# A change to a kernel

A Trainium2 kernel in raw Bass. Each change is traced through the code before it is run; then its result is given, and at the end why.

## The inputs

From the reference program:

~~~python
D_MODEL = 1024
BATCH = 1
SEQ = 128
DEPTH = 2
DEC_BATCH = 1
DEC_SEQ = 256
PAST_LEN = 128
GRID_W = 64
BLOCK_Q = 128
ROPE_BASE = 10000.0
EPS = 1e-6
N_BRANCH = 4
BRANCH_WIDTH = D_MODEL // 2
A_HEAD_DIM = 64
A_HEADS = BRANCH_WIDTH // A_HEAD_DIM
A_KV_HEADS = 2
B_GROUPS = 4
B_GROUP_DIM = BRANCH_WIDTH // B_GROUPS
B_CHUNK = 128
C_HEADS = 4
C_HEAD_DIM = BRANCH_WIDTH // C_HEADS
C_CHUNK = 128
D_HEADS = 4
D_VDIM = BRANCH_WIDTH // D_HEADS
D_HALF_DIM = D_VDIM // 2
PEER_HEADS = 8
PEER_NKEYS = 128
PEER_EXPERTS = PEER_NKEYS * PEER_NKEYS
PEER_QDIM = 256
PEER_TOPK = 16
PEER_BLOCK = 128
ALPHA = (2 * DEPTH) ** 0.25
BETA = (8 * DEPTH) ** -0.25
IN_WIDTH = sum(IN_SPLITS)
IN_SPLIT_POINTS = tuple(int(p) for p in np.cumsum(IN_SPLITS)[:-1])
kernel_name = 'hybrid_flow_backbone_step'
F32 = jnp.float32
~~~

The reference program's inputs, by name, type and shape:

~~~text
x_prompt: float32 [1, 128, 1024]
x_sample: float32 [1, 256, 1024]
cache_a_k: float32 [1, 2, 128, 2, 64]
cache_a_v: float32 [1, 2, 128, 2, 64]
cache_d_k: float32 [1, 2, 128, 4, 2, 64]
cache_d_v: float32 [1, 2, 128, 4, 128]
state_c_C: float32 [1, 2, 2, 4, 128, 128]
state_c_n: float32 [1, 2, 2, 4, 128]
state_c_m: float32 [1, 2, 2, 4]
c: float32 [1, 1024]
c_ctx: float32 [1024]
w_mod: float32 [2, 1024, 6144]
b_mod: float32 [2, 6144]
w_in: float32 [2, 1024, 9488]
attn_qk_gain: float32 [2, 2, 64]
gmlp_ws: float32 [2, 4, 128, 128]
gmlp_b: float32 [2, 4, 128]
mlstm_gate_bias: float32 [2, 2, 2, 4]
mlstm_gn: float32 [2, 4, 128]
diff_lambda: float32 [2, 4, 64]
diff_gn: float32 [2, 4, 128]
w_branch: float32 [2, 4, 512, 1024]
w_out: float32 [2, 1024, 1024]
ln_g: float32 [2, 2, 1024]
ln_b: float32 [2, 2, 1024]
peer_wq: float32 [2, 1024, 2048]
peer_keys: float32 [2, 8, 2, 128, 128]
peer_u: float32 [2, 16384, 1024]
peer_v: float32 [2, 16384, 1024]
~~~

## The kernel

This version passes the check below. Parts that the changes do not touch are left out, as marked.

~~~python
import math
from contextlib import ExitStack
import concourse.bass as bass
from concourse import mybir
DM = 1024
DEPTH = 2
P = 128
TILES = 3
T = TILES * P
KC = DM // P
BW = DM // 2
AH, AG, AD = 8, 2, 64
CH, CD = 4, 128
DH, DD, DV = 4, 64, 128
# ... lines 15 to 17 left out
PH, PKEYS, PTOP, PQ = 8, 128, 16, 128
EXPERTS = PKEYS * PKEYS
PICKS = PH * PTOP
# ... lines 21 to 44 left out
MERGE_ORDER = (0, 3, 1, 2)
MERGES = [(n, j) for n in MERGE_ORDER for j in range(KC)]
GAP = 2
C_FILL = [MERGES[GAP * g:GAP * (g + 1)] for g in range(2 * len(C_UNITS))]
LAST_MERGES = MERGES[GAP * 2 * len(C_UNITS):]
# ... lines 50 to 58 stand in the diff
    return out
def tensor_jobs():
    out = mod_jobs(0)
    for l in range(DEPTH):
        out += [("xT", l, t, hf) for t in range(TILES) for hf in range(2)]
# ... lines 64 to 66 left out
        for i in range(len(A_UNITS) + LAG_V):
# ... lines 68 to 71 left out
            if i >= LAG_V and (i - LAG_V) % AH == 0:
                out.append(("oA", l, (i - LAG_V) // AH))
# ... lines 74 to 107 left out
        out += [("out", l, hf, t) for hf in range(2) for t in range(TILES)]
        for t in range(TILES):
            out += [("x2T", l, t, 0), ("x2T", l, t, 1)]
        for t in range(TILES):
# ... lines 112 to 122 stand in the diff
    for j in jobs:
        if j[0] in HELD:
            b = HELD[j[0]][held % 2]
# ... lines 126 to 131 left out
    return out
N_PARAMS = 16
# ... lines 134 to 140 stand in the diff
            out += [(("wg", l, n, 0), ("gate", l, n, 3)), (("wb", l, n), ("br", l, n, 7)),
                    (("wg", l, n, 1), ("gate", l, n, 7))]
        out += [(("out", l, hf), ("out", l, hf, TILES - 1)) for hf in range(2)]
# ... lines 144 to 150 stand in the diff
          mlstm_gn, diff_lambda, diff_gn, w_branch, w_out, ln_g, ln_b, peer_wq, peer_keys, peer_u,
          peer_v, consts, y_prompt, y_sample, new_a_k, new_a_v, new_d_k, new_d_v, new_c_C, new_c_n,
          new_c_m):
    f32, u32 = mybir.dt.float32, mybir.dt.uint32
    ALU, ACT, X = mybir.AluOpType, mybir.ActivationFunctionType, mybir.AxisListType.X
    ctx = ExitStack()
    with ctx:
# ... lines 158 to 160 left out
        def sem(name):
            if name not in named:
                named[name] = ctx.enter_context(nc.semaphore(name))
            return named[name]
        x = sb("x", TILES * DM).rearrange("p (t d) -> p t d", t=TILES)
        hT = sb("hT", KC * T).rearrange("p (c t) -> p c t", c=KC)
        ring = sb("ring", RING * SLOT_W).rearrange("p (s n) -> p s n", s=RING)
        work = sb("work", 3076)
        cst = sb("cst", 1024 + 32)
        pars = sb("pars", 1180)
        states = sb("states", 2 * 2 * CH * (CD + 1))
        small = sb("small", 512)
# ... lines 173 to 197 left out
        merged = arena[:, d_at:d_at + KC * T].rearrange("p (c t) -> p c t", c=KC)
# ... lines 199 to 204 left out
        qTp = take(16 * T).rearrange("p (b t) -> p b t", b=16)
        keysT = take(16 * P).rearrange("p (b k) -> p b k", b=16)
        S = take(16 * PKEYS).rearrange("p (b k) -> p b k", b=16)
        cand = take(2048)
# ... lines 209 to 214 stand in the diff
        diag = work[:, 0:512].rearrange("p (h s) -> p h s", h=CH)
        kws = diag
        Mx = work[:, 512:1024].rearrange("p (h s) -> p h s", h=CH)
        Wc = work[:, 1024:1536].rearrange("p (h s) -> p h s", h=CH)
        WT = work[:, 1536:2048].rearrange("p (h s) -> p h s", h=CH)
        ND = work[:, 2048:2048 + CH * (CD + 1)].rearrange("p (h e) -> p h e", h=CH)
        tmp = work[:, 2564:2564 + 512]
        kd_flat = kTD.rearrange("p g k -> p (g k)")
        sg = kd_flat[:, 0:2 * T].rearrange("p (s k) -> p s k", s=2)
# ... lines 224 to 230 stand in the diff
        rope_cs = cst[:, 768:1024].rearrange("p (a t d) -> p a t d", a=2, t=2)
        iota16 = cst[:, 1024:1040]
# ... lines 233 to 242 left out
        c_state = states[:, 0:2 * SW].rearrange("p (a h e) -> p a h e", a=2, h=CH)
        c_new = states[:, 2 * SW:4 * SW].rearrange("p (a h e) -> p a h e", a=2, h=CH)
        modcol = small[:, 0:128].rearrange("p (l a c n) -> p l a c n", l=DEPTH, a=4, c=KC)
        silu_c = small[:, 128:144].rearrange("p (c n) -> p c n", c=KC)
# ... lines 247 to 264 left out
        idx_slot = sb("idx_slot", 2 * SLOTS, u32).rearrange("p (a s) -> p a s", a=2)
# ... lines 266 to 269 left out
        tops = states[:, 0:256].rearrange("p (b k) -> p b k", b=16)
        ixs_u = states[:, 256:512].bitcast(u32).rearrange("p (b k) -> p b k", b=16)
        ixs_f = states[:, 512:768].rearrange("p (b k) -> p b k", b=16)
        best = states[:, 768:896].rearrange("p (h k) -> p h k", h=PH)
        pos = states[:, 896:1024].bitcast(u32).rearrange("p (h k) -> p h k", h=PH)
        pos_p = states[:, 1024:1152].bitcast(u32).rearrange("p (h k) -> p h k", h=PH)
# ... lines 276 to 284 stand in the diff
        turn = turns(jobs)
        filled = [sem(f"bank{i}_filled") for i in range(8)]
        emptied = [sem(f"bank{i}_emptied") for i in range(8)]
        loads = weight_loads()
        load_at = {key: i for i, (key, _) in enumerate(loads)}
        slot_loaded = [sem(f"weights{i}_loaded") for i in range(RING)]
        def wait_filled(eng, *job):
            b, k = turn[job]
            eng.wait_ge(filled[b], k + 1)
            return bank[b]
        def wait_emptied(eng, *job):
            b, k = turn[job]
            eng.wait_ge(emptied[b], k + 1)
        def empties(eng, ins, *job):
            b, k = turn[job]
            ins.then_inc(emptied[b], 1)
            eng.wait_ge(emptied[b], k + 1)
        def slot(eng, *key):
            i = load_at[key]
            if eng is not None:
                eng.wait_ge(slot_loaded[i % RING], 16 * (i // RING + 1))
            return ring[:, i % RING, :]
        def n_of(l, t):
            return l * TILES + t
        block = ctx.enter_context(nc.Block())
        @block.sync
        def _(sp):
# ... lines 312 to 314 left out
            def load(key):
                i = load_at[key]
                if i >= RING:
                    wait_filled(sp, *loads[i - RING][1])
                dst = ring[:, i % RING, :]
                kind, l = key[0], key[1]
# ... lines 321 to 330 stand in the diff
                    _, s, w = BLOCKS[key[2]]
                    sp.dma_start(dst[:, 0:KC * w].rearrange("p (c n) -> p c n", c=KC),
                                 w_in[l, :, s:s + w].rearrange("(c p) n -> p c n", p=P))\
                      .then_inc(slot_loaded[i % RING], 16)
                    return
                elif kind == "wg":
                    s = C_GATES + key[2] * DM + key[3] * 512
                    src = w_in[l, :, s:s + 512]
                elif kind == "wb":
                    sp.dma_start(dst.rearrange("p (c n) -> p c n", c=4),
                                 w_branch[l, key[2]].rearrange("(c p) n -> p c n", p=P))\
                      .then_inc(slot_loaded[i % RING], 16)
                    return
                elif kind == "out":
                    src = w_out[l, :, key[2] * 512:(key[2] + 1) * 512]
                elif kind == "q":
                    src = peer_wq[l, :, key[2] * 512:(key[2] + 1) * 512]
                else:
                    sp.dma_start(dst[:, 0:16 * PQ].rearrange("p (b d) -> p b d", b=16),
                                 peer_keys[l].rearrange("h a k d -> k (h a) d")).then_inc(slot_loaded[i % RING], 16)
                    return
                sp.dma_start(dst.rearrange("p (c n) -> p c n", c=KC), src.rearrange("(c p) n -> p c n", p=P))\
                  .then_inc(slot_loaded[i % RING], 16)
# ... lines 354 to 360 stand in the diff
                    load(("proj", l, b))
                if l:
                    sp.wait_ge(sem("x_final"), n_of(l - 1, TILES - 1) + 1)
                pl = sem("params_loaded")
                sp.dma_start(gains, attn_qk_gain[l].rearrange("a d -> (a d)").partition_broadcast(P)).then_inc(pl, 16)
                sp.dma_start(cg_bias, mlstm_gate_bias[l].rearrange("a b h -> (a b h)").partition_broadcast(P)).then_inc(pl, 16)
                sp.dma_start(lam_v, diff_lambda[l].rearrange("a d -> (a d)").partition_broadcast(P)
                             .rearrange("p (a b d) -> p a b d", a=2, b=2)).then_inc(pl, 16)
                sp.dma_start(gn, mlstm_gn[l].rearrange("h d -> (h d)").partition_broadcast(P)).then_inc(pl, 16)
                sp.dma_start(dgn, diff_gn[l].rearrange("h d -> (h d)").partition_broadcast(P)).then_inc(pl, 16)
# ... lines 371 to 375 left out
                sp.dma_start(m_lat.rearrange("p a h -> p (a h)"),
                             state_c_m[0, l].rearrange("a h -> (a h)").partition_broadcast(P)).then_inc(pl, 16)
# ... lines 378 to 383 left out
                for b in range(RING, len(BLOCKS)):
                    load(("proj", l, b))
                for n in MERGE_ORDER:
                    load(("wg", l, n, 0))
# ... lines 388 to 394 stand in the diff
                sp.dma_start(gl1[:, 2, :], ln_g[l, 0].partition_broadcast(P)).then_inc(g1, 16)
                sp.dma_start(gl1[:, 3, :], ln_b[l, 0].partition_broadcast(P)).then_inc(g1, 16)
                for hf in range(2):
                    load(("out", l, hf))
# ... lines 399 to 415 stand in the diff
                sp.wait_ge(sem("x_final"), n_of(DEPTH - 1, t) + 1)
                sp.dma_start(y_sample[0, (t - 1) * P:t * P, :], x[:, t, :]).then_inc(sem("y_stored"), 16)
            sp.wait_ge(sem("y_stored"), 48)
        @block.tensor
        def _(pe):
            at = [0]
            def begin(*job):
                assert jobs[at[0]] == job, (jobs[at[0]], job)
                at[0] += 1
                b, k = turn[job]
                if k:
                    pe.wait_ge(emptied[b], k)
                return bank[b]
            def done(ins, *job):
                ins.then_inc(filled[turn[job][0]], 1)
            def transposes(job, srcs):
                out = begin(*job)
# ... lines 433 to 444 stand in the diff
                        wait_emptied(pe, "mod", l, j)
                        for i in range(4):
                            last = pe.matmul(out[:, 2 * i:2 * i + 2], m_stage[:, j % 2, i * P:(i + 1) * P],
                                             ident[0:2, 0:2], start=True, stop=True)
                        done(last, "mcol", l, j)
            pe.wait_ge(sem("consts_loaded"), 16)
            pe.wait_ge(sem("silu_ready"), 1)
            modulation(0)
            for l in range(DEPTH):
                if l == 0:
                    pe.wait_ge(sem("x_loaded"), 32)
                for t in range(TILES):
                    if l:
                        pe.wait_ge(sem("x_final"), n_of(l - 1, t) + 1)
                    for hf in range(2):
                        transposes(("xT", l, t, hf), [x[:, t, (4 * hf + i) * P:(4 * hf + i + 1) * P] for i in range(4)])
# ... lines 461 to 494 left out
                for t in range(TILES):
                    pe.wait_ge(sem("qa_ready"), n_of(l, t) + 1)
# ... lines 497 to 505 left out
                for i in range(n_a + LAG_V):
                    if i < n_a:
                        t, h = A_UNITS[i]
                        k0, nk = KEY_SLOTS[t][0] * P, len(KEY_SLOTS[t]) * P
                        half = slice(64 * (h % 2), 64 * (h % 2) + 64)
# ... lines 511 to 532 left out
                for t in range(TILES):
                    pe.wait_ge(sem("qd_ready"), n_of(l, t) + 1)
# ... lines 535 to 542 left out
                for i in range(n_d + LAG_V):
                    if i < n_d:
                        t, h = D_UNITS[i]
                        k0, nk = KEY_SLOTS[t][0] * P, len(KEY_SLOTS[t]) * P
                        for j in range(2):
                            half = slice(64 * j, 64 * j + 64)
# ... lines 549 to 572 left out
                for t in range(TILES):
                    pe.wait_ge(sem("vn_ready"), n_of(l, t) + 1)
# ... lines 575 to 657 left out
                for t in range(TILES):
                    pe.wait_ge(sem("x_mid"), n_of(l, t) + 1)
                    for hf in range(2):
                        transposes(("x2T", l, t, hf), [x[:, t, (4 * hf + i) * P:(4 * hf + i + 1) * P] for i in range(4)])
                for t in range(TILES):
                    for hf in range(2):
                        wait_emptied(pe, "x2T", l, t, hf)
                        transposes(("h2", l, t, hf), [hT[:, 4 * hf + i, t * P:(t + 1) * P] for i in range(4)])
                for j in range(2 * PH):
                    wq = slot(pe, "q", l, j // 4).rearrange("p (c n) -> p c n", c=KC)
                    out = begin("q", l, j)
                    for k in range(KC):
                        last = pe.matmul(out[:, 0:T], wq[:, k, (j % 4) * P:(j % 4 + 1) * P], hT[:, k, :],
                                         start=k == 0, stop=k == KC - 1)
# ... lines 672 to 677 left out
                for j in range(2 * PH):
                    wait_emptied(pe, "q", l, j)
                for t in range(TILES):
                    for i in range(4):
                        out = begin("sc", l, t, i)
                        for k in range(4):
# ... lines 684 to 691 stand in the diff
            steps = [0]
            def step(ins):
                ins.then_inc(sem("act_steps"), 1)
                steps[0] += 1
                act.wait_ge(sem("act_steps"), steps[0])
            def copy_out(job, dst, width=512, scale=None):
                src = wait_filled(act, *job)[:, 0:width]
                if len(dst.shape) == 3:
                    src = src.rearrange("p (a b) -> p a b", a=dst.shape[1])
                if scale is None:
# ... lines 702 to 709 stand in the diff
                    job = ("proj", l, b, t)
                    if name == "cg":
                        copy_out(job, cg[:, t, :], 16)
                    elif name == "ck":
                        copy_out(job, ck[:, t, :], 512, CD ** -0.5)
                    elif name == "cv":
                        copy_out(job, cv[:, t, :, 0:CD])
                    elif name == "co":
                        src = wait_filled(act, *job)
                        empties(act, act.activation(co[:, t, :], src, ACT.Sigmoid), *job)
                    else:
                        copy_out(job, {"aq": aq, "akv": akv, "dq": dq, "dk": dk, "dv": dv, "bu": bu,
                                       "bv": bv, "cq": cq}[name][:, t, :], w)
                def merge(n, j):
# ... lines 724 to 727 left out
                    empties(act, act.activation(sg[:, j % 2, :], src[:, 0:T], ACT.Sigmoid), "gate", l, n, j)
# ... lines 729 to 731 left out
                copy_out(("wsT", l), wsT)
                for t in range(TILES):
# ... lines 734 to 739 stand in the diff
                    nk = len(KEY_SLOTS[t]) * P
                    if i >= 6:
                        wait_filled(act, "pTA", l, i - 6)
                    act.wait_ge(sem("a_negmax"), l * n_a + i + 1)
                    src = wait_filled(act, "sA", l, i)
                    step(act.activation(pr[:, i % 6, 0:nk], src[:, 0:nk], ACT.Exp, bias=negm[:, i:i + 1],
                                        scale=AD ** -0.5, accum_out=sums[:, i:i + 1]))
                    act.sem_inc(emptied[turn["sA", l, i][0]], 1)
# ... lines 748 to 752 left out
                for t in range(TILES):
                    copy_out(("qTD", l, t), qTD[:, :, t * P:(t + 1) * P])
# ... lines 755 to 760 left out
                for i in range(n_d + LAG_T):
                    if i < n_d:
# ... lines 763 to 768 left out
                        for j in range(2):
                            act.wait_ge(sem("d_negmax"), 2 * (l * n_d + i) + j + 1)
                            src = wait_filled(act, "sD", l, i, j)
                            step(act.activation(pr[:, (2 * i + j) % 6, 0:nk], src[:, 0:nk], ACT.Exp,
                                                bias=negm[:, 2 * i + j:2 * i + j + 1], scale=DD ** -0.5,
                                                accum_out=sums[:, 2 * i + j:2 * i + j + 1]))
                            act.sem_inc(emptied[turn["sD", l, i, j][0]], 1)
# ... lines 776 to 802 left out
                for u, (t, a) in enumerate(C_UNITS):
# ... lines 804 to 818 left out
                    for p2 in range(2):
                        src = wait_filled(act, "num", l, u, p2).rearrange("p (h e) -> p h e", h=2)[:, :, 0:CD + 1]
                        empties(act, act.copy(ND[:, 2 * p2:2 * p2 + 2, :], src), "num", l, u, p2)
                    for n, j in C_FILL[2 * u + 1]:
                        merge(n, j)
                for t in range(TILES):
                    copy_out(("yT", l, 2, t), yT[2][:, :, t * P:(t + 1) * P])
# ... lines 826 to 828 left out
                for t in range(TILES):
                    for hf in range(2):
                        copy_out(("h2", l, t, hf), h2[:, t, hf * 512:(hf + 1) * 512])
                for j in range(2 * PH):
                    copy_out(("q", l, j), qTp[:, j, :], T)
                for i in range(4):
# ... lines 835 to 847 stand in the diff
        @block.vector
        def _(v):
            steps = [0]
            def step(ins):
                ins.then_inc(sem("vec_steps"), 1)
                steps[0] += 1
                v.wait_ge(sem("vec_steps"), steps[0])
# ... lines 855 to 859 left out
            def bc(ap, shape, axis):
                return ap.unsqueeze(axis).to_broadcast(shape)
            def rope(src, n, t):
# ... lines 863 to 870 left out
                step(v.tensor_tensor(s3, s3, bc(rope_cs[:, 0, t, :], [P, n, 64], 1), ALU.mult))
                step(v.tensor_tensor(src, src, tmp[:, 0:n * 64], ALU.add))
            def rms_heads(src, n, d):
                s3 = src.rearrange("p (n d) -> p n d", n=n)
                step(v.tensor_tensor(tmp[:, 0:n * d], src, src, ALU.mult))
                step(v.tensor_reduce(ms[:, 0:n], tmp[:, 0:n * d].rearrange("p (n d) -> p n d", n=n), X, ALU.add))
                step(v.tensor_scalar(ms[:, 0:n], ms[:, 0:n], 1.0 / d, EPS, ALU.mult, ALU.add))
                inv_sqrt(n)
                step(v.tensor_tensor(s3, s3, bc(rs[:, 0:n], [P, n, d], 2), ALU.mult))
            def modulate(job, l, t, hf, which):
                src = wait_filled(v, *job)
                cond = 0 if t == 0 else 1
                for i in range(4):
                    k = 4 * hf + i
                    last = v.tensor_scalar(hT[:, k, t * P:(t + 1) * P], src[:, i * P:(i + 1) * P],
# ... lines 886 to 909 stand in the diff
                step(last)
                step(v.bn_aggr(aggr[:, 0, :], stats[:, 0:2, :].rearrange("p a s -> p (a s)")))
                step(v.tensor_scalar(ms[:, 0:1], aggr[:, 0, 1:2], EPS, None, ALU.add))
                inv_sqrt(1)
                step(v.tensor_scalar(xt, xt, aggr[:, 0, 0:1], rs[:, 0:1], ALU.subtract, ALU.mult))
                step(v.tensor_tensor(xt, xt, lg, ALU.mult))
                step(v.tensor_tensor(xt, xt, lb, ALU.add))
            v.memset(small[:, 468:472], 0.0)
# ... lines 918 to 924 stand in the diff
                    for hf in range(2):
                        modulate(("xT", l, t, hf), l, t, hf, 0)
# ... lines 927 to 930 left out
                step(v.tensor_reduce(lam_e, tmp[:, 0:128].rearrange("p (a d) -> p a d", a=2), X, ALU.add))
                v.sem_inc(sem("lam_sums"), 1)
                for t in range(TILES):
# ... lines 934 to 936 left out
                    step(v.tensor_tensor(q3, q3, bc(gains[:, 0, :], [P, AH, AD], 1), ALU.mult))
# ... lines 938 to 1018 left out
                        empties(v, v.tensor_copy(yD[:, t, :], bank[turn["oD", l, t][0]]), "oD", l, t)
# ... lines 1020 to 1066 left out
                def merge(n, j):
                    wait_emptied(v, "gate", l, n, j)
                    src = wait_filled(v, "br", l, n, j)[:, 0:T]
                    dst = merged[:, j, :] if n == MERGE_ORDER[0] else prod
# ... lines 1071 to 1080 left out
                for u, (t, a) in enumerate(C_UNITS):
# ... lines 1082 to 1097 left out
                    if u in C_UPDATES:
                        dst = m_lat[:, a, :] if t else m_out[:, a, :]
# ... lines 1100 to 1173 left out
                for hf in range(2):
                    cols = slice(hf * 512, (hf + 1) * 512)
                    for t in range(TILES):
                        src = wait_filled(v, "out", l, hf, t)
                        empties(v, v.tensor_tensor(z, src, gl1[:, 0 if t == 0 else 1, cols], ALU.mult),
                                "out", l, hf, t)
                        step(v.scalar_tensor_tensor(out=x[:, t, cols], in0=x[:, t, cols], scalar=ALPHA, in1=z,
                                                    op0=ALU.mult, op1=ALU.add))
                        v.sem_inc(sem("x_mixed"), 1)
                for t in range(TILES):
                    layer_norm(x[:, t, :], gl1[:, 2, :], gl1[:, 3, :])
                    v.sem_inc(sem("x_mid"), 1)
                for t in range(TILES):
# ... lines 1187 to 1193 stand in the diff
                    r3 = rep.rearrange("p (b k) -> p b k", b=16)
                    for b in range(16):
                        last = v.max(tops[:, b, 0:8], S[:, b, :])
                    step(last)
                    for b in range(16):
                        v.max_index(ixs_u[:, b, 0:8], tops[:, b, 0:8], S[:, b, :])
                        last = v.match_replace(r3[:, b, :], tops[:, b, 0:8], S[:, b, :], -3.0e38)
                    step(last)
                    v.sem_inc(sem("scores_used"), 1)
# ... lines 1203 to 1225 left out
                    for h in range(PH):
                        last = v.max_index(pos[:, h, 8:16], best[:, h, 8:16], q3[:, h, :])
                    step(last)
                    r4 = rep.rearrange("p (h a b) -> p h a b", h=PH, a=PTOP)
                    x4 = ixs_f.rearrange("p (h a) k -> p h a k", a=2)
                    for a, dst in ((0, e_a), (1, e_b)):
# ... lines 1232 to 1236 left out
                        step(v.tensor_tensor(r4, bc(pos_f, [P, PH, PTOP, PTOP], 3),
                                             iota16.unsqueeze(1).unsqueeze(1).to_broadcast([P, PH, PTOP, PTOP]),
                                             ALU.is_equal))
# ... lines 1240 to 1246 stand in the diff
                    v.sem_inc(sem("gate_args"), 1)
                    v.wait_ge(sem("gate_exps"), n + 1)
# ... lines 1249 to 1254 stand in the diff
                    with v.Fori(0, ROUNDS // 2) as k:
                        for half in range(2):
                            c8 = k * 2 + half
                            for j in range(SLOTS):
                                v.wait_ge(sem(f"row{j}_loaded"), (c8 + (2 * n * ROUNDS + 1)) * 16)
                                v.tensor_tensor_reduce(out=rows[:, j, :], in0=rows[:, j, :], in1=h2[:, t, :],
                                                       scale=1.0, scalar=0.0, op0=ALU.mult, op1=ALU.add,
                                                       accum_out=dots[:, half, j:j + 1])\
                                 .then_inc(sem("rows_free"), 1)
                            v.wait_ge(sem("rows_free"), c8 * SLOTS + (used0 + 2 * SLOTS))
                            v.tensor_copy(act_a[:, bass.ds(c8 * SLOTS, SLOTS)], dots[:, half, :])\
# ... lines 1266 to 1280 stand in the diff
                                                       in1=acc, op0=ALU.mult, op1=ALU.add)\
                                 .then_inc(sem("rows_free"), 1)
                                v.wait_ge(sem("rows_free"), c8 * SLOTS + (used0 + PICKS + SLOTS + j + 1))
                    v.wait_ge(sem("gl2_loaded"), 16 * (4 * l + (3 if t == 0 else 4)))
                    step(v.tensor_tensor(acc, acc, gl2[:, 0, :], ALU.mult))
                    step(v.scalar_tensor_tensor(out=x[:, t, :], in0=x[:, t, :], scalar=ALPHA, in1=acc,
# ... lines 1287 to 1294 stand in the diff
            def powers(count):
                for _ in range(count):
# ... lines 1297 to 1314 stand in the diff
                wait_emptied(g, "proj", l, BLK["akv"], 0)
                kv = sem("kv_stored")
# ... lines 1317 to 1322 left out
                powers(2 * TILES)
# ... lines 1324 to 1328 left out
                with nc.allow_non_contiguous_dma("one column of the states"):
                    for a in range(2):
                        g.dma_start(new_c_n[0, l, a].rearrange("h d -> d h"), c_new[:, a, :, CD]).then_inc(st, 16)
                g.dma_start(new_c_m[0, l].rearrange("a h -> (a h)").unsqueeze(0),
                            m_out[0:1].rearrange("p a h -> p (a h)")).then_inc(st, 16)
                powers(TILES)
                powers(TILES)
                for t in range(TILES):
                    n = n_of(l, t)
                    g.wait_ge(sem("idx_ready"), n + 1)
# ... lines 1339 to 1362 stand in the diff
        "state_c_m", "c", "c_ctx", "w_mod", "b_mod", "w_in", "attn_qk_gain", "gmlp_ws", "gmlp_b",
        "mlstm_gate_bias", "mlstm_gn", "diff_lambda", "diff_gn", "w_branch", "w_out", "ln_g", "ln_b",
        "peer_wq", "peer_keys", "peer_u", "peer_v"]
_OUTS = [(1, P, DM), (1, 2 * P, DM), (1, DEPTH, P, AG, AD), (1, DEPTH, P, AG, AD), (1, DEPTH, P, DH, 2, DD),
         (1, DEPTH, P, DH, DV), (1, DEPTH, 2, CH, CD, CD), (1, DEPTH, 2, CH, CD), (1, DEPTH, 2, CH)]
# ... lines 1368 to 1406 left out
~~~

## The check

Each version is built for the chip and then run in the instruction-level simulator with its race detector on. The run must end, and the outputs must be finite and agree with the reference within bounds. A version can fail by a data race, a semaphore race, a deadlock, NaN or inf, wrong values, a read of memory that it has not written, or a refusal by the build. The simulator fills memory that was never written with NaN and refuses most reads of bytes that still belong to an earlier tile.

## Change 1, to the kernel above

~~~diff
--- before.py
+++ after.py
@@ -50,9 +50,13 @@
 assert [n for n, _ in LAST_MERGES] == [2] * KC
 SLOTS = 8
 ROUNDS = PICKS // SLOTS
-def mod_jobs(l):
+MODS = 12
+EARLY_MODS = 4
+PE_ROUNDS = 4
+PE_PICKS = PE_ROUNDS * SLOTS
+def mod_jobs(l, first=0, last=MODS):
     out = []
-    for j in range(12):
+    for j in range(first, last):
         out.append(("mod", l, j))
         if j // 2 in (0, 1, 3, 4):
             out.append(("mcol", l, j))
@@ -112,11 +116,16 @@
             out += [("h2", l, t, 0), ("h2", l, t, 1)]
         out += [("q", l, j) for j in range(2 * PH)]
         out += [("kT", l, i) for i in range(4)]
-        out += [("sc", l, t, i) for t in range(TILES) for i in range(4)]
+        out += [("sc", l, 0, i) for i in range(4)]
         if l + 1 < DEPTH:
-            out += mod_jobs(l + 1)
+            out += mod_jobs(l + 1, 0, EARLY_MODS)
+        out += [("sc", l, 1, i) for i in range(4)]
+        if l + 1 < DEPTH:
+            out += mod_jobs(l + 1, EARLY_MODS)
+        out += [("sc", l, 2, i) for i in range(4)]
+        out += [("vsum", l, t, hf) for t in range(TILES - 1) for hf in range(2)]
     return out
-HELD = {"oA": (6, 7), "oD": (6, 7)}
+HELD = {"oA": (6, 7), "oD": (6, 7), "vsum": (6, 7)}
 BANKS = 6
 def turns(jobs):
     used, out, i, held = [0] * 8, {}, 0, 0
@@ -134,7 +143,7 @@
 RING = 3
 SLOT_W = KC * 512
 def weight_loads():
-    out = [(("mod", 0, j), ("mod", 0, j)) for j in range(12)]
+    out = [(("mod", 0, j), ("mod", 0, j)) for j in range(MODS)]
     for l in range(DEPTH):
         out += [(("proj", l, b), ("proj", l, b, TILES - 1)) for b in range(len(BLOCKS))]
         for n in MERGE_ORDER:
@@ -144,7 +153,7 @@
         out += [(("q", l, c), ("q", l, 4 * c + 3)) for c in range(4)]
         out += [(("keys", l), ("kT", l, 3))]
         if l + 1 < DEPTH:
-            out += [(("mod", l + 1, j), ("mod", l + 1, j)) for j in range(12)]
+            out += [(("mod", l + 1, j), ("mod", l + 1, j)) for j in range(MODS)]
     return out
 def build(nc, x_prompt, x_sample, cache_a_k, cache_a_v, cache_d_k, cache_d_v, state_c_C, state_c_n,
           state_c_m, c, c_ctx, w_mod, b_mod, w_in, attn_qk_gain, gmlp_ws, gmlp_b, mlstm_gate_bias,
@@ -209,6 +218,7 @@
         rep = take(2048)
         rows = take(SLOTS * DM).rearrange("p (s d) -> p s d", s=SLOTS)
         acc = take(DM)
+        spread_w = qTp.rearrange("p b t -> p (b t)")[:, 0:PE_PICKS * P].rearrange("p (k q) -> p k q", k=PE_PICKS)
         gl2 = hT.rearrange("p c t -> p (c t)").rearrange("p (a d) -> p a d", a=3)
         pr = work[:, 0:6 * 384].rearrange("p (s k) -> p s k", s=6)
         pt = work[:, 6 * 384:8 * 384].rearrange("p (s k) -> p s k", s=2)
@@ -224,7 +234,7 @@
         prod = kd_flat[:, 2 * T:3 * T]
         z = work[:, 0:512]
         m_stage = work[0:2, 0:1024].rearrange("p (s n) -> p s n", s=2)
-        b_stage = work[0:2, 1024:2048].rearrange("p (s n) -> p s n", s=2)
+        b_stage = work[0:1, 1024:2048].rearrange("p (s n) -> p s n", s=2)
         ident, ones = cst[:, 0:128], cst[:, 128:256]
         tri = cst[:, 256:512].rearrange("p (a t) -> p a t", a=2)
         negmask = cst[:, 512:768].rearrange("p (a t) -> p a t", a=2)
@@ -276,9 +286,9 @@
         pos_f = states[:, 1152:1280].rearrange("p (h k) -> p h k", h=PH)
         e_a = states[:, 1280:1408].rearrange("p (h k) -> p h k", h=PH)
         e_b = states[:, 1408:1536].rearrange("p (h k) -> p h k", h=PH)
-        idx = states[:, 1536:1664].bitcast(u32)
-        act_a = states[:, 1664:1792]
-        coef = states[:, 1792:1920]
+        idx = states[:, 1536:1792].bitcast(u32).rearrange("p (a k) -> p a k", a=2)
+        act_a = states[:, 1792:1920]
+        coef = states[:, 1920:2048]
         bank = [ctx.enter_context(nc.psum_tensor(f"bank{i}", [P, 512], f32))[:, :] for i in range(8)]
         mod_dram = nc.dram_tensor("mod_rows", (DEPTH, 2, 6 * DM), f32, kind="Internal").ap()
         jobs = tensor_jobs()
@@ -321,10 +331,10 @@
                 if kind == "mod":
                     j = key[2]
                     if j >= 2 or l:
-                        wait_emptied(sp, "mod", *((l, j - 2) if j >= 2 else (l - 1, 10 + j)))
+                        wait_filled(sp, "mod", *((l, j - 2) if j >= 2 else (l - 1, MODS - 2 + j)))
                     if l and j == 0:
                         sp.wait_ge(sem("x_mixed"), 2 * TILES * l)
-                    sp.dma_start(b_stage[:, j % 2, :], b_mod[l, j * 512:(j + 1) * 512].partition_broadcast(2))\
+                    sp.dma_start(b_stage[:, j % 2, :], b_mod[l, j * 512:(j + 1) * 512].unsqueeze(0))\
                       .then_inc(sem(f"b_mod{j % 2}_loaded"), 16)
                     src = w_mod[l, :, j * 512:(j + 1) * 512]
                 elif kind == "proj":
@@ -354,7 +364,7 @@
             with nc.allow_non_contiguous_dma("columns of small vectors"):
                 sp.dma_start(cond_raw[:, :, 0], c_ctx.rearrange("(c p) -> p c", p=P)).then_inc(sem("cond_loaded"), 16)
                 sp.dma_start(cond_raw[:, :, 1], c[0].rearrange("(c p) -> p c", p=P)).then_inc(sem("cond_loaded"), 16)
-            for j in range(12):
+            for j in range(MODS):
                 load(("mod", 0, j))
             for l in range(DEPTH):
                 for b in range(RING):
@@ -388,7 +398,8 @@
                     load(("wb", l, n))
                     load(("wg", l, n, 1))
                 wait_filled(sp, "yT", l, 2, TILES - 1)
-                sp.wait_ge(sem("mod_stored"), 16 * 12 * (l + 1))
+                for i in range(2):
+                    sp.wait_ge(sem(f"mod_stored{i}"), 16 * MODS // 2 * (l + 1))
                 g1 = sem("gl1_loaded")
                 for n in range(2):
                     sp.dma_start(gl1[:, n, :], mod_dram[l, n, 2 * DM:3 * DM].partition_broadcast(P)).then_inc(g1, 16)
@@ -399,17 +410,20 @@
                 for k in range(4):
                     load(("q", l, k))
                 load(("keys", l))
+                if l + 1 < DEPTH:
+                    for j in range(RING):
+                        load(("mod", l + 1, j))
                 wait_filled(sp, "q", l, 2 * PH - 1)
                 wait_filled(sp, "h2", l, TILES - 1, 1)
                 g2 = sem("gl2_loaded")
                 sp.dma_start(gl2[:, 0, :], mod_dram[l, 0, 5 * DM:6 * DM].partition_broadcast(P)).then_inc(g2, 16)
                 sp.dma_start(gl2[:, 1, :], ln_g[l, 1].partition_broadcast(P)).then_inc(g2, 16)
                 sp.dma_start(gl2[:, 2, :], ln_b[l, 1].partition_broadcast(P)).then_inc(g2, 16)
+                if l + 1 < DEPTH:
+                    for j in range(RING, MODS):
+                        load(("mod", l + 1, j))
                 sp.wait_ge(sem("x_final"), n_of(l, 0) + 1)
                 sp.dma_start(gl2[:, 0, :], mod_dram[l, 1, 5 * DM:6 * DM].partition_broadcast(P)).then_inc(g2, 16)
-                if l + 1 < DEPTH:
-                    for j in range(12):
-                        load(("mod", l + 1, j))
             sp.wait_ge(sem("x_final"), n_of(DEPTH - 1, 0) + 1)
             sp.dma_start(y_prompt[0], x[:, 0, :]).then_inc(sem("y_stored"), 16)
             for t in (1, 2):
@@ -433,12 +447,14 @@
                 for i, s in enumerate(srcs):
                     last = pe.transpose(out[:, i * P:(i + 1) * P], s, ident)
                 done(last, *job)
-            def modulation(l):
-                for j in range(12):
+            def modulation(l, first=0, last_j=MODS):
+                for j in range(first, last_j):
                     out = begin("mod", l, j)
+                    pe.wait_ge(sem(f"b_mod{j % 2}_loaded"), 16 * (MODS // 2 * l + j // 2 + 1))
+                    pe.matmul(out[0:2, :], ones[0:1, 0:2], b_stage[:, j % 2, :], start=True, stop=False)
                     w = slot(pe, "mod", l, j).rearrange("p (c n) -> p c n", c=KC)
                     for k in range(KC):
-                        last = pe.matmul(out[0:2, :], silu_c[:, k, :], w[:, k, :], start=k == 0, stop=k == KC - 1)
+                        last = pe.matmul(out[0:2, :], silu_c[:, k, :], w[:, k, :], start=False, stop=k == KC - 1)
                     done(last, "mod", l, j)
                     if j // 2 in (0, 1, 3, 4):
                         out = begin("mcol", l, j)
@@ -684,8 +700,22 @@
                             last = pe.matmul(out[:, k * P:(k + 1) * P], qTp[:, 4 * i + k, t * P:(t + 1) * P],
                                              keysT[:, 4 * i + k, :], start=True, stop=True)
                         done(last, "sc", l, t, i)
-                if l + 1 < DEPTH:
-                    modulation(l + 1)
+                    if l + 1 < DEPTH and t < 2:
+                        modulation(l + 1, *((0, EARLY_MODS) if t == 0 else (EARLY_MODS, MODS)))
+                for t in range(TILES - 1):
+                    n = n_of(l, t)
+                    out = [begin("vsum", l, t, hf) for hf in range(2)]
+                    pe.wait_ge(sem("weights_spread"), l * (TILES - 1) + t + 1)
+                    for c8 in range(PE_ROUNDS):
+                        for j in range(SLOTS):
+                            i = c8 * SLOTS + j
+                            pe.wait_ge(sem(f"row{j}_loaded"), (2 * n * ROUNDS + ROUNDS + c8 + 1) * 16)
+                            for hf in range(2):
+                                last = pe.matmul(out[hf], spread_w[:, i, :], rows[:, j, hf * 512:(hf + 1) * 512],
+                                                 start=i == 0, stop=i == PE_PICKS - 1)
+                            last.then_inc(sem("rows_free"), 1)
+                    pe.wait_ge(sem("rows_free"), (2 * n + 1) * PICKS + SLOTS + PE_PICKS)
+                    pe.sem_inc(sem("v_summed"), 1)
             assert at[0] == len(jobs)
         @block.scalar
         def _(act):
@@ -702,8 +732,31 @@
                     empties(act, act.copy(dst, src), *job)
                 else:
                     empties(act, act.mul(dst, src, scale), *job)
+            def modulation(l, first=0, last_j=MODS):
+                if l and first == 0:
+                    act.wait_ge(sem("x_mixed"), 2 * TILES * l)
+                for j in range(first, last_j):
+                    src = wait_filled(act, "mod", l, j)
+                    if j >= 2 or l:
+                        act.wait_ge(sem(f"mod_stored{j % 2}"), 16 * (MODS // 2 * l + j // 2))
+                        jj, ll = (j - 2, l) if j >= 2 else (MODS - 2 + j, l - 1)
+                        if jj // 2 in (0, 1, 3, 4):
+                            wait_filled(act, "mcol", ll, jj)
+                    empties(act, act.copy(m_stage[:, j % 2, :], src[0:2, :]), "mod", l, j)
+                    act.dma_start(mod_dram[l, :, j * 512:(j + 1) * 512], m_stage[:, j % 2, :])\
+                       .then_inc(sem(f"mod_stored{j % 2}"), 16)
+                    if j // 2 in (0, 1, 3, 4):
+                        src = wait_filled(act, "mcol", l, j)
+                        a = {0: 0, 1: 1, 3: 2, 4: 3}[j // 2]
+                        dst = modcol[:, l, a, 4 * (j % 2):4 * (j % 2) + 4, :].rearrange("p c n -> p (c n)")
+                        if a % 2:
+                            last = act.activation(dst, src[:, 0:8], ACT.Identity, bias=1.0)
+                        else:
+                            last = act.copy(dst, src[:, 0:8])
+                        empties(act, last, "mcol", l, j)
             act.wait_ge(sem("cond_loaded"), 32)
             act.activation(silu_c, cond_raw, ACT.Sigmoid).then_inc(sem("cond_sigmoid"), 1)
+            modulation(0)
             for l in range(DEPTH):
                 def project(b, t):
                     name, _, w = BLOCKS[b]
@@ -734,6 +787,8 @@
                     copy_out(("qTA", l, t), qTA[:, :, t * P:(t + 1) * P])
                 for s in range(4):
                     copy_out(("kTA", l, s), kTA[:, :, s * P:(s + 1) * P], 256)
+                for i in range(2):
+                    act.wait_ge(sem(f"mod_stored{i}"), 16 * MODS // 2 * (l + 1))
                 n_a = len(A_UNITS)
                 for i in range(n_a):
                     t, h = A_UNITS[i]
@@ -835,13 +890,20 @@
                     copy_out(("kT", l, i), keysT[:, 4 * i:4 * i + 4, :])
                 for t in range(TILES):
                     n = n_of(l, t)
-                    if t:
-                        act.wait_ge(sem("scores_used"), n)
-                    for i in range(4):
-                        copy_out(("sc", l, t, i), S[:, 4 * i:4 * i + 4, :])
+                    if t == 0:
+                        for i in range(4):
+                            copy_out(("sc", l, t, i), S[:, 4 * i:4 * i + 4, :])
+                        if l + 1 < DEPTH:
+                            modulation(l + 1, 0, EARLY_MODS)
+                    if t + 1 < TILES:
+                        act.wait_ge(sem("scores_used"), n + 1)
+                        for i in range(4):
+                            copy_out(("sc", l, t + 1, i), S[:, 4 * i:4 * i + 4, :])
                     act.wait_ge(sem("gate_args"), n + 1)
                     step(act.activation(best, best, ACT.Exp))
                     act.sem_inc(sem("gate_exps"), 1)
+                    if l + 1 < DEPTH and t == 0:
+                        modulation(l + 1, EARLY_MODS)
                     act.wait_ge(sem("dots_ready"), n + 1)
                     step(act.activation(act_a, act_a, ACT.Gelu))
                     act.sem_inc(sem("gelu_ready"), 1)
@@ -886,24 +948,6 @@
                                            modcol[:, l, which + 1, k, cond:cond + 1],
                                            modcol[:, l, which, k, cond:cond + 1], ALU.mult, ALU.add)
                 empties(v, last, *job)
-            def modulation(l):
-                for j in range(12):
-                    src = wait_filled(v, "mod", l, j)
-                    v.wait_ge(sem(f"b_mod{j % 2}_loaded"), 16 * (6 * l + j // 2 + 1))
-                    if j >= 2 or l:
-                        v.wait_ge(sem(f"mod_stored{j % 2}"), 16 * (6 * l + j // 2))
-                        jj, ll = (j - 2, l) if j >= 2 else (10 + j, l - 1)
-                        if jj // 2 in (0, 1, 3, 4):
-                            wait_filled(v, "mcol", ll, jj)
-                    empties(v, v.tensor_tensor(m_stage[:, j % 2, :], src[0:2, :], b_stage[:, j % 2, :], ALU.add),
-                            "mod", l, j)
-                    v.sem_inc(sem("mod_row"), 1)
-                    if j // 2 in (0, 1, 3, 4):
-                        src = wait_filled(v, "mcol", l, j)
-                        a = {0: 0, 1: 1, 3: 2, 4: 3}[j // 2]
-                        dst = modcol[:, l, a, 4 * (j % 2):4 * (j % 2) + 4, :].rearrange("p c n -> p (c n)")
-                        add = 1.0 if a % 2 else 0.0
-                        empties(v, v.tensor_scalar(dst, src[:, 0:8], add, None, ALU.add), "mcol", l, j)
             def layer_norm(xt, lg, lb):
                 for i in range(2):
                     last = v.bn_stats(stats[:, i, :], xt[:, i * 512:(i + 1) * 512])
@@ -918,7 +962,7 @@
             v.wait_ge(sem("cond_sigmoid"), 1)
             v.tensor_tensor(silu_c, silu_c, cond_raw, ALU.mult).then_inc(sem("silu_ready"), 1)
             v.wait_ge(sem("consts_loaded"), 16)
-            modulation(0)
+            v.wait_ge(sem("ms_set"), 1)
             for l in range(DEPTH):
                 lam_init = 0.8 - 0.6 * math.exp(-0.3 * l)
                 for t in range(TILES):
@@ -1187,7 +1231,7 @@
                     for hf in range(2):
                         modulate(("x2T", l, t, hf), l, t, hf, 2)
                 v.wait_ge(sem("state_stored"), 16 * 5 * (l + 1))
-                for t in range(TILES):
+                def pick_experts(t):
                     n = n_of(l, t)
                     for i in range(4):
                         wait_emptied(v, "sc", l, t, i)
@@ -1240,7 +1284,7 @@
                         step(v.tensor_tensor(r4, r4, bc(x4[:, :, a, :], [P, PH, PTOP, PTOP], 2), ALU.mult))
                         step(v.tensor_reduce(dst, r4, X, ALU.add))
                     step(v.tensor_scalar(e_a, e_a, float(PKEYS), float(l * EXPERTS), ALU.mult, ALU.add))
-                    step(v.tensor_tensor(idx.rearrange("p (h k) -> p h k", h=PH), e_a, e_b, ALU.add))
+                    step(v.tensor_tensor(idx[:, n % 2, :].rearrange("p (h k) -> p h k", h=PH), e_a, e_b, ALU.add))
                     v.sem_inc(sem("idx_ready"), 1)
                     step(v.tensor_copy(gmax, best[:, :, 0]))
                     step(v.tensor_tensor(best, best, bc(gmax, [P, PH, PTOP], 2), ALU.subtract))
@@ -1249,6 +1293,9 @@
                     step(v.tensor_reduce(gmax, best, X, ALU.add))
                     step(v.reciprocal(gmax, gmax))
                     step(v.tensor_tensor(best, best, bc(gmax, [P, PH, PTOP], 2), ALU.mult))
+                pick_experts(0)
+                for t in range(TILES):
+                    n = n_of(l, t)
                     used0 = 2 * PICKS * n
                     if n == 0:
                         v.sem_inc(sem("rows_free"), SLOTS)
@@ -1266,15 +1313,28 @@
                              .then_inc(sem("dots_kept"), 1)
                             v.wait_ge(sem("dots_kept"), c8 + (n * ROUNDS + 1))
                     v.sem_inc(sem("dots_ready"), 1)
-                    step(v.memset(acc, 0.0))
                     v.wait_ge(sem("gelu_ready"), n + 1)
                     step(v.tensor_tensor(coef, act_a, best.rearrange("p h k -> p (h k)"), ALU.mult))
-                    with v.Fori(0, ROUNDS // 2) as k:
+                    if t + 1 < TILES:
+                        wait_filled(v, "sc", l, TILES - 1, 3)
+                        step(v.tensor_tensor(spread_w, bc(ident, [P, PE_PICKS, P], 1),
+                                             bc(coef[:, 0:PE_PICKS], [P, PE_PICKS, P], 2), ALU.mult))
+                        v.sem_inc(sem("weights_spread"), 1)
+                        pick_experts(t + 1)
+                        v.wait_ge(sem("v_summed"), l * (TILES - 1) + t + 1)
+                        for hf in range(2):
+                            empties(v, v.tensor_copy(acc[:, hf * 512:(hf + 1) * 512],
+                                                     bank[turn["vsum", l, t, hf][0]]), "vsum", l, t, hf)
+                    else:
+                        step(v.memset(acc, 0.0))
+                    first = PE_ROUNDS if t + 1 < TILES else 0
+                    rounds = n * ROUNDS - (l * (TILES - 1) + t) * PE_ROUNDS
+                    with v.Fori(first // 2, ROUNDS // 2) as k:
                         for half in range(2):
                             c8 = k * 2 + half
                             v.tensor_copy(coefs[:, half, :], coef[:, bass.ds(c8 * SLOTS, SLOTS)])\
                              .then_inc(sem("coefs_ready"), 1)
-                            v.wait_ge(sem("coefs_ready"), c8 + (n * ROUNDS + 1))
+                            v.wait_ge(sem("coefs_ready"), c8 + (rounds - first + 1))
                             for j in range(SLOTS):
                                 v.wait_ge(sem(f"row{j}_loaded"), (c8 + (2 * n * ROUNDS + ROUNDS + 1)) * 16)
                                 v.scalar_tensor_tensor(out=acc, in0=rows[:, j, :], scalar=coefs[:, half, j:j + 1],
@@ -1287,8 +1347,6 @@
                                                 op0=ALU.mult, op1=ALU.add))
                     layer_norm(x[:, t, :], gl2[:, 1, :], gl2[:, 2, :])
                     v.sem_inc(sem("x_final"), 1)
-                    if l + 1 < DEPTH and t == 1:
-                        modulation(l + 1)
         @block.gpsimd
         def _(g):
             done = [0]
@@ -1297,18 +1355,9 @@
                     done[0] += 1
                     g.wait_ge(sem("squares_ready"), done[0])
                     g.tensor_tensor(rs, ms, nhalf, ALU.pow).then_inc(sem("roots_ready"), 1)
-            def store_rows(l):
-                for j in range(12):
-                    g.wait_ge(sem("mod_row"), 12 * l + j + 1)
-                    g.dma_start(mod_dram[l, :, j * 512:(j + 1) * 512], m_stage[:, j % 2, :])\
-                     .then_inc(sem(f"mod_stored{j % 2}"), 16)
-                g.wait_ge(sem("mod_stored0"), 16 * 6 * (l + 1))
-                g.wait_ge(sem("mod_stored1"), 16 * 6 * (l + 1))
-                g.sem_inc(sem("mod_stored"), 16 * 12)
             g.memset(ms, 1.0).then_inc(sem("ms_set"), 1)
             g.wait_ge(sem("ms_set"), 1)
             g.wait_ge(sem("consts_loaded"), 16)
-            store_rows(0)
             for l in range(DEPTH):
                 powers(2 * TILES)
                 g.wait_ge(sem("ak_ready"), l + 1)
@@ -1339,24 +1388,27 @@
                     for phase, table in enumerate((peer_u, peer_v)):
                         flat = table.rearrange("l e d -> (l e) d")
                         base = (2 * n + phase) * ROUNDS
-                        with g.Fori(0, ROUNDS // 2) as k:
-                            for half in range(2):
-                                c8 = k * 2 + half
-                                g.wait_ge(sem("rows_free"), c8 * SLOTS + (base * SLOTS + 1))
+                        def gather(r, half):
+                            g.wait_ge(sem("rows_free"), r * SLOTS + (base * SLOTS + 1))
+                            g.sem_inc(sem("slots_claimed"), 1)
+                            g.tensor_copy(idx_slot[:, half, :], idx[:, n % 2, bass.ds(r * SLOTS, SLOTS)])\
+                             .then_inc(sem("indices_ready"), 1)
+                            g.wait_ge(sem("indices_ready"), r + (base + 1))
+                            g.sem_inc(sem("slots_claimed"), 1)
+                            for j in range(SLOTS):
+                                g.wait_ge(sem("rows_free"), r * SLOTS + (base * SLOTS + j + 1))
                                 g.sem_inc(sem("slots_claimed"), 1)
-                                g.tensor_copy(idx_slot[:, half, :], idx[:, bass.ds(c8 * SLOTS, SLOTS)])\
-                                 .then_inc(sem("indices_ready"), 1)
-                                g.wait_ge(sem("indices_ready"), c8 + (base + 1))
-                                g.sem_inc(sem("slots_claimed"), 1)
-                                for j in range(SLOTS):
-                                    g.wait_ge(sem("rows_free"), c8 * SLOTS + (base * SLOTS + j + 1))
-                                    g.sem_inc(sem("slots_claimed"), 1)
-                                    g.indirect_dma_start(rows[:, j, :], None, flat,
-                                                         bass.IndirectOffsetOnAxis(ap=idx_slot[:, half, j:j + 1], axis=0))\
-                                     .then_inc(sem(f"row{j}_loaded"), 16)
-                    powers(1)
-                    if l + 1 < DEPTH and t == 1:
-                        store_rows(l + 1)
+                                g.indirect_dma_start(rows[:, j, :], None, flat,
+                                                     bass.IndirectOffsetOnAxis(ap=idx_slot[:, half, j:j + 1], axis=0))\
+                                 .then_inc(sem(f"row{j}_loaded"), 16)
+                        gather(0, 0)
+                        if t and phase == 0:
+                            powers(1)
+                        with g.Fori(0, ROUNDS // 2 - 1) as k:
+                            gather(k * 2 + 1, 1)
+                            gather(k * 2 + 2, 0)
+                        gather(ROUNDS - 1, 1)
+                powers(1)
             g.wait_ge(sem("kv_stored"), 64 * DEPTH)
             g.wait_ge(sem("state_stored"), 16 * 5 * DEPTH)
 _INS = ["x_prompt", "x_sample", "cache_a_k", "cache_a_v", "cache_d_k", "cache_d_v", "state_c_C", "state_c_n",
~~~

### Trace

1. The diff, in order.
   - Constants MODS=12, EARLY_MODS=4, PE_ROUNDS=4, PE_PICKS=32. `mod_jobs` takes a range.
   - Jobs become sc0, mods 0-3, sc1, mods 4-11, sc2, then four `vsum` jobs per layer in HELD banks 6 and 7.
   - `spread_w` is laid over `qTp`. `b_stage` shrinks to one partition. `idx` doubles, and `act_a` and `coef` move.
   - SP: b_mod waits on `filled`, there are two `mod_stored` waits, and mod loads for l+1 come earlier.
   - PE: bias matmul, split modulation, vsum loop with `rows_free` increments.
   - ACT: takes over modulation and its DMA stores; score copies are reordered.
   - Vector: modulation removed, `ms_set` wait, `pick_experts` one tile ahead, Fori from 2 for two tiles.
   - Pool: `store_rows` removed, gather peeled, `powers(1)` moved.

2. Space. `states` is 2*2*4*129 = 2064 columns. `idx` is 1536:1792, `act_a` 1792:1920, `coef` 1920:2048, so all fit and none overlap. `spread_w` needs 32*128 = 4096 of `qTp`'s 6144 columns.

3. Bias matmul. `ones[0:1, 0:2]` is K=1, M=2, and `b_stage[:, j % 2, :]` is [1,512], both from partition 0. The output is two rows of one bank. It starts the group and the eight weight matmuls carry `start=False`, so the row is bias plus product. PE waits `16*(6l + j//2 + 1)`: 16 for j=0 or 1, 96 for j=11, and 112 for l=1, j=0. Can SP overwrite the half too early? It waits `filled` of mod j-2, whose last matmul follows the bias read. For l=1, j=0 that is mod (0,10), plus `x_mixed` 6. Closed.

4. `m_stage` on ACT. For j=2 the wait is `mod_stored0` >= 16 and mcol 0 filled. For l=1, j=0 it is 96, and mod 10 has no mcol. The copy passes through `empties`, which waits for completion before `act.dma_start`. Each parity semaphore has one DMA in flight. Before `pr` overwrites that part of `work`, ACT waits both at 96*(l+1). SP waits the same 96*(l+1) before reading `mod_dram`, replacing Pool's aggregate. The left-out users of `work` cannot be traced; none of the printed PEER buffers lies in `work`.

5. `modcol` now has an ACT writer and a Vector reader. Does `modulate` wait for it? It waits only for xT filled. PE executed `wait_emptied(pe, "mod", l, 9)` before mcol 9, and ACT empties mod 9 only after the completed mcol 8 copy. The xT matmuls follow on PE, so blocks 0-3, used by `which`=0, are covered. Block 9 serves `which`=2, read much later, after ACT has drained later projection banks. `bias=1.0` with Identity gives the former added 1.0. Removing Vector's modulation removes the chain to Pool's `ms` memset; `v.wait_ge(sem("ms_set"), 1)` restores it.

6. SP and score order for deadlock. Mod 2 for l+1 waits mod 0 filled, which PE runs after sc0. ACT drains sc0 with no `scores_used` wait, then handles mods 0-3. SP issues gl2 after q and h2, then loads mods 3-11. ACT drains sc1 after Vector's first `scores_used`, does the exp, then mods 4-11, all before waiting for `dots_ready`. Vector's wait for sc(l,2,3) filled needs, besides SP's mod loads in layer 0, earlier banks emptied. With mods, those are mod banks. In layer 1, numbering sc from 0, the jobs 8-11 reuse banks of jobs 2-5: sc0's last two and sc1's first two, already drained. No cycle.

7. `spread_w`. Vector waits sc(l,2,3) filled, so every PE read of `qTp` is over. Each [P,P] slice is `ident` times coef[q,i]; as stationary operand it yields coef[q,i]*rows[q,d]. For t=1 the overwrite follows `v_summed` for t=0. PE waits `weights_spread` 1, 2 in layer 0 and 3, 4 in layer 1, matching.

8. PE accumulation. Does `vsum` reach two different banks? Per layer the printed held jobs are oA for three tiles, oD for three, then four vsum, so hf 0 and 1 alternate over 6 and 7. Each bank holds one group, started at i=0 and stopped at i=31. `begin` orders them after the oD copies. Vector copies both halves after `v_summed` through `empties`.

9. `rows_free`. Tile 0: initial 8, dots bring it to 136, 32 PE increments to 168. PE waits (0+1)*128+8+32 = 168. Vector then resumes with c8=4, j=0 waiting 32+0+128+8+1 = 169. Tile 1 PE end: 3*128+40 = 424, equal to 8+256+128+32. Vector's dots increments are waited on before `weights_spread`, so the two engines' increments never mix. The increment sits on the hf=1 matmul; the Trainium skill's page on the tensor engine says matmuls complete in program order, so hf=0 has read the slot too.

10. Row waits. PE c8=0, n=0 waits (16+1)*16 = 272 and c8=3 waits 320; Vector's c8=4 waits 336. Slot j is not regathered until the matching `rows_free`, so one DMA per row semaphore is in flight.

11. `coefs_ready`. Rounds before tiles n=0..5 are 0, 12, 24, 40, 52, 64; the formula gives 0, 16-4, 32-8, 48-8, 64-12, 80-16, the same. With c8=4 and first=4 the wait is rounds+1. For t=2, first=0 and `acc` is cleared.

12. Pool gather. Rounds are 0; then 1,2 through 13,14; then 15: sixteen, with half = parity. `idx_slot` half r is rewritten only after a row of round r-1 was consumed, so round r-2's DMAs have landed. `idx` for n+1 goes into the other half; pick n+2 rewrites n's half after tile n's rows were all consumed. Layer 1, tile 0 uses half 1, last used by n=1.

13. `powers(1)`. For t=1, Pool waits `idx_ready` for t=1, then gather(0,0), which needs all rows of tile 0 released; Vector does this before its layer norm. Then one power serves tile 0; t=2 serves tile 1; the final one serves tile 2. Three calls match three layer norms.

14. `best` and `act_a`. `coef` is computed before `pick_experts(t + 1)` rewrites `best`. ACT, having signalled `gelu_ready`, goes to tile t+1, where it copies sc(t+2) if any and waits `gate_args`, so `gate_exps` n+2 arrives. `act_a` is rewritten only after `coef` was read.

15. Weighing. No fault was found. The riskiest new access is PE reading `rows` and `spread_w` beside the expert picking; it closes with `weights_spread`, `row{j}_loaded`, and the `rows_free` wait before `v_summed`. What remains is left-out users of `work` and the immediate bias. The forecast is a pass.

Verdict before the run: it passes the check (chance of passing: 84 in 100).

### Result

The version passed the check.

## Why change 1 passed

A near version failed with a data race:

~~~text
RaceCondition: Single-core race (core 0)
WRITE(small) without proper synchronization with prior op WRITE(small) which is Pool instruction #5, but this WRITE is only synchronized with Pool instructions through #4.
Prior Instruction I-12705 :  PL Memset out=[dt.float32@small_set+232:[[512, 128], [1, 16]]] mode=Const constant=1065353216  update:S[ms_set]++1
Current Instruction I-7341 : DVE TensorReduce wait:S[vec_steps]>=4 out=[dt.float32@small_set+232:[[512, 128], [1, 8]]] in=[dt.float32@work_set+2564:[[3076, 128], [64, 8], [1, 64]]] op=AluOpType.add axis=AxisListType.X  update:S[vec_steps]++1
~~~

From that version to this one (the hunks that bear on the fault; 3 others are left out):

~~~diff
--- before.py
+++ after.py
@@ -962,4 +963,5 @@
             v.tensor_tensor(silu_c, silu_c, cond_raw, ALU.mult).then_inc(sem("silu_ready"), 1)
             v.wait_ge(sem("consts_loaded"), 16)
+            v.wait_ge(sem("ms_set"), 1)
             for l in range(DEPTH):
                 lam_init = 0.8 - 0.6 * math.exp(-0.3 * l)
~~~

The easiest break was an ordering that the removed code had supplied as a by-product. Pool writes `ms` with `g.memset(ms, 1.0).then_inc(sem("ms_set"), 1)`, and Vector later reduces into the same columns in `rms_heads`.

Before the change, Vector's `modulation(0)` waited on `mod_stored0` and `mod_stored1`. Pool's DMAs raised those only after `g.wait_ge(sem("ms_set"), 1)`, so the memset was ordered before Vector's first write. The change moves modulation and its stores to ACT, and that path no longer includes Pool. Vector's printed start-up waits `cond_sigmoid` and `consts_loaded` do not cover the memset either.

The near version shows the result. Its message names Pool's Memset I-12705, which writes 16 columns at `small_set+232` and updates `ms_set`. Against it stands DVE TensorReduce I-7341, which writes 8 columns at the same offset and is synchronized only through Pool #4, while the Memset is #5. The line `v.wait_ge(sem("ms_set"), 1)` before the layer loop orders that pair.

The rule comes from the message: a write must be synchronized with another engine's earlier write to the same bytes. The other new sharing also holds: `weights_spread`, the row semaphores and the PE wait of 168 before `v_summed` order the new matmuls. The simulator pass does not settle chip behaviour; not run there.

The trace in hindsight. The forecast was right. Step 5 decided it: it names the lost chain to Pool's memset and the `ms_set` wait that replaces it. Step 15 ranks the PE reads of `rows` and `spread_w` as riskier, but the near run's reported race was the one from step 5. The recounts agree: `rows_free` 168, 169 and 424, row waits 272, 320 and 336, and rounds 0, 12, 24, 40, 52, 64. Step 4 left open the unprinted users of `work`, and step 15 the immediate bias; the pass settles both for the simulator only. Steps 5, 6 and 8 rest partly on left-out lines, namely the projection jobs, the bank rotation in `turns`, the `oD` jobs, which step 8 calls printed although only their copy is, and the `oA` copies.

To carry over. When a block of waits moves from one engine to another, list every earlier write that those waits ordered only indirectly, start-up memsets included, and find the line that now orders each one.
